# A change to a kernel

A Trainium2 kernel in raw Bass. Each change is traced through the code before it is run; then its result is given, and at the end why.

## The inputs

From the reference program:

~~~python
D_MODEL = 1024
BATCH = 1
SEQ = 256
DEPTH = 2
HEAD_DIM = 64
MEM_DIM = D_MODEL // 4
MEM_HEADS = MEM_DIM // HEAD_DIM
MEM_LEN = 256
FOX_DIM = D_MODEL - MEM_DIM
FOX_HEADS = FOX_DIM // HEAD_DIM
CONV_DIM = D_MODEL - MEM_DIM
CONV_WIDTH = 31
Q_BLOCK = 128
D_FF = ((8 * D_MODEL // 3 + 127) // 128) * 128
N_EXPERTS = 8
TOP_K = 2
EXPERT_FF = 7 * D_MODEL // 2
EXPERT_BLOCK = 128
N_FOX = (DEPTH + 1) // 2
N_CONV = DEPTH // 2
EPS = 1e-6
NEG_INF = -1e30
DEPTH_2 = 1
CHUNK = 64
N_DIFF_HEADS = 4
N_SB_HEADS = 8
DIFF_WIDTH = N_DIFF_HEADS * 2 * HEAD_DIM
SB_WIDTH = N_SB_HEADS * HEAD_DIM
MIX_WIDTH = DIFF_WIDTH + SB_WIDTH
IN_WIDTH = 3 * MIX_WIDTH
D_FF_2 = 4 * D_MODEL
ROPE_THETA = 10000.0
NORM_EPS = 1e-6
N_MOD = 6
_drawn_inputs = setup_inputs
def setup_inputs(seed=0):
    out = dict(first_inputs(seed))
    for name, value in second_inputs(seed + 1).items():
        if name != "x":
            out[name + "_2"] = value
    return out
def setup_inputs(seed=0):
    import zlib
    import numpy as np
    out = dict(_drawn_inputs(seed))
    spreads = {}
    factors = {'norm_mix': 3.631,
     'norm_mem': 8.0,
     'g_mq': 8.0,
     'g_mk': 8.0,
     'fox_g_q': 8.0,
     'fox_g_k': 7.895,
     'conv_b_in': 3.987,
     'conv_dw_b': 3.052,
     'conv_ln_g': 4.541,
     'conv_ln_b': 5.178,
     'ada_b_2': 3.416,
     'mix_norm_g_2': 8.0,
     'lambda_q1_2': 8.0,
     'lambda_k1_2': 8.0,
     'lambda_k2_2': 8.0,
     'diff_subln_g_2': 158.892,
     'ffn_norm_g_2': 18.603,
     'final_norm_g_2': 23.795}
    for name, (base, spread) in spreads.items():
        noise = np.random.default_rng([zlib.crc32(name.encode()), seed]).standard_normal(out[name].shape)
        drawn = base * np.exp(spread * noise) if base else spread * noise
        out[name] = __import__('jax').numpy.asarray(drawn.astype(out[name].dtype))
    for name, factor in factors.items():
        out[name] = (out[name] * factor).astype(out[name].dtype)
    return out
~~~

## The kernel

This version passes the check below. Parts that the changes do not touch are left out, as marked.

~~~python
from contextlib import ExitStack
import numpy as np
import concourse.bass as bass
from concourse import mybir
F32 = mybir.dt.float32
F32R = mybir.dt.float32r
I32 = mybir.dt.int32
U32 = mybir.dt.uint32
ALU = mybir.AluOpType
ACT = mybir.ActivationFunctionType
AX_X = mybir.AxisListType.X
P = 128
D = 1024
KT = D // P
T = 256
# ... lines 16 to 31 left out
def taps_beside_attention():
    left = {0: list(range(EARLY, TAPS)), 1: list(range(EARLY, TAPS)), 2: list(range(TAPS)), 3: list(range(SHARED, TAPS))}
    order = []
    while any(left.values()):
# ... lines 36 to 38 left out
        order.append((c, left[c].pop(0)))
# ... lines 40 to 43 left out
def taps_through(order, c):
    return max(n for n, (chunk, _) in enumerate(order) if chunk == c) + 1
# ... lines 46 to 117 left out
FF0_CH = FF0 // T
FF2_CH = FF2 // T
MOE_CH = EFF // 512
ADA_UNITS = 6 * D // T
def ffn_order(n, ins, out):
    order = []
    for c in range(n):
        order += [f"{name}{c}" for name in ins]
        if c:
            order.append(f"{out}{c - 1}")
    return order + [f"{out}{n - 1}"]
def with_modulation(order):
    out, n = [], 0
    for name in order:
        out.append(name)
# ... lines 133 to 138 left out
FF0_ORDER = with_modulation(ffn_order(FF0_CH, ("g", "u"), "d"))
# ... lines 140 to 143 left out
UNITS_B = ([f"{w}{j}" for j in range(2) for w in ("sq", "sk", "sv")] + [f"{w}{j}" for w in ("dk", "dq", "dv")
           for j in range(2)] + [f"wo{j}" for j in range(4)]
           + ffn_order(FF2_CH, ("a",), "b"))
UNITS = UNITS_A + UNITS_B
NUMBER = {name: n for n, name in enumerate(UNITS)}
SPLIT = [name for name in UNITS if not name.startswith("ada")]
POS = {name: p for p, name in enumerate(SPLIT)}
QK_UNITS = ["mk0", "mq0", "fq0", "fk0", "fq1", "fk1", "fq2", "fk2", "mk1", "mq1"]
FOX_UNITS = UNITS_A[:12]
FOX_STEP = {h: i for i, h in enumerate([*range(9, 17), *range(19, 23)])}
# ... lines 154 to 164 left out
MOE_BANK = {use: (b, len(uses), j) for b, uses in MOE_USES.items() for j, use in enumerate(uses)}
# ... lines 166 to 168 left out
    def add(self, name, bank, own_signal=False, own_drain=False):
# ... lines 170 to 175 left out
def build(nc, x_dram, mem_dram, c_dram, cst_dram, cols_dram, main_dram, moe_dram, out):
    ctx = ExitStack()
    with ctx:
# ... lines 179 to 181 left out
        def sem(name):
            if name not in sems:
                sems[name] = ctx.enter_context(nc.semaphore(name))
            return sems[name]
# ... lines 186 to 190 left out
        ah = sb("ah", [P, 2, 512], F32R)
        al = sb("al", [P, 2, 512], F32R)
        hT = sb("hT", [P, KT, T])
        big = sb("big", [P, 8192])
        sqz = sb("sqz", [P, 2048])
# ... lines 196 to 207 left out
        mod = sb("mod", [P, 48])
# ... lines 209 to 270 left out
        normed = view(0, KT, T, sqz)
        negc = rn[0:FOX_HEADS, :]
        GATES = 5
        def gate(h):
            at = 3 * P * (h % GATES)
            return sqz[:, at:at + 3 * P]
# ... lines 277 to 282 left out
        sb_b = view(0, 4, 3 * P, sqz)
        sub_q = view(0, 4, T, sqz)
        rope_sin = sqz[:, 1536:2048].rearrange("p (a b) -> p a b", a=2)
# ... lines 286 to 292 left out
        ps = ctx.enter_context(nc.psum_tensor("ps", [P, 8, 512], F32))
# ... lines 294 to 298 left out
        S = Sessions()
# ... lines 300 to 357 left out
        for c in range(FF0_CH):
# ... lines 359 to 368 left out
        for j, name in enumerate(CI_ORDER):
# ... lines 370 to 373 left out
        for j, c in enumerate(PE_CHUNKS):
# ... lines 375 to 428 left out
        for c in range(FF2_CH):
            product(f"a{c}", c % 4)
        for j in range(4):
            product(f"down2_{j}", 4 + j)
        S.add("nsum7", 0)
# ... lines 434 to 438 left out
        def fox_out(g):
            at = slice(T * g, T * g + T)
            return (flat(ah)[:, at], flat(al)[:, at]) if g < 4 else [t[:, maps[2 * g]["to"], :] for t in (xh, xl)]
        def fox_pv(g):
            return bank(f"pv{g}")[:, 0:T]
        def bank(name):
            return ps[:, S.at[name][0], :]
        def claim(pe, name):
            b, _, k = S.at[name]
            if k:
                pe.wait_ge(sem(f"drained{b}"), k)
        def wait_filled(eng, name):
            b, k, _ = S.at[name]
            eng.wait_ge(sem(f"filled{b}"), k)
        def wait_drained(eng, name):
            b, _, k = S.at[name]
            eng.wait_ge(sem(f"drained{b}"), k + 1)
        def filled(name):
            return sem(f"filled{S.at[name][0]}")
# ... lines 458 to 465 stand in the diff
                eng.wait_ge(sem("sq_added"), added[-1] + 1)
            else:
                eng.wait_ge(sem("norm_sq"), 4 * k + j + 1)
        def past_moe(count, nb):
            return count if nb is None else nb * MOE_UNITS + count
        def wait_done(eng, name, nb=None):
            eng.wait_ge(sem("unit_done"), past_moe(POS[name] + 1, nb))
        def wait_loaded(eng, n, nb=None):
            turns = 16 * (n // RAW + 1)
            eng.wait_ge(sem(f"ring_loaded{n % RAW}"), turns if nb is None else nb * (16 * MOE_UNITS // RAW) + turns)
        RAW_STREAM = {name: r for r, name in enumerate(
            ("mem0", "x", "ffn0", "mem1", "mix1", "ffn1", "mix2", "ffn2", "final"))}
        SPLIT_STREAM = {name: s for s, name in enumerate(("mem0", "x", "ffn0", "mem1", "mix1", "mix2", "ffn2"))}
        def wait_raw(eng, name, k=KT - 1):
            eng.wait_ge(sem("norm_raw"), KT * RAW_STREAM[name] + k + 1)
        def wait_hi(eng, name, k=KT - 1):
# ... lines 482 to 492 left out
        def _(sp):
            def load(n, nb=None):
                if n >= RAW:
# ... lines 496 to 498 left out
                    elif n >= U0 + RAW or n < U0:
# ... lines 500 to 512 left out
            sp.dma_start(flat(hT), x_dram).then_inc(sem("ld_x"), 16)
# ... lines 514 to 526 left out
            for j in range(MOE_UNITS):
                sp.wait_ge(sem("lo_ready"), POS0 + j - RAW + 1)
                load_expert(j, slice(0, 1))
# ... lines 530 to 551 left out
            for k in range(0, KT, 2):
                wait_raw(sp, "final", k + 1)
                sp.dma_start(out[:, T * k:T * (k + 2)], sqz[:, T * k:T * (k + 2)]).then_inc(sem("stored"), 16)
            sp.wait_ge(sem("stored"), 16 * KT // 2)
        @block.gpsimd
        def _(pool):
# ... lines 558 to 606 left out
            def hidden_lo(c, count):
                pool.wait_ge(sem("hid_hi"), count)
                pool.tensor_tensor(al[:, c % 2, :], sg[:, c % 2, :], ah[:, c % 2, :].bitcast(F32),
                                   ALU.subtract).then_inc(sem("hid_lo"), 1)
            for name in FF0_ORDER:
                if name[0] == "u":
                    hidden_lo(int(name[1:]), int(name[1:]) + 1)
                if name == f"u{FF0_CH - 1}":
# ... lines 615 to 674 left out
            for c in range(FF2_CH):
                hidden_lo(c, FF0_CH + c + 1)
        @block.scalar
        def _(act):
# ... lines 679 to 700 left out
            def square(src, dst, j):
                act.activation(dst[:, 512 * j:512 * j + 512], pair_of(src, j), ACT.Square).then_inc(sem("norm_sq"), 1)
# ... lines 703 to 719 left out
            def norm_hi_shifted(name, at):
                for k in range(KT):
                    wait_raw(act, name, k)
                    act.activation(xh[:, k, :], normed[:, k, :], ACT.Identity,
                                   bias=mod[:, at + k:at + k + 1]).then_inc(sem("norm_hi"), 1)
            def qk_square(k):
# ... lines 726 to 729 left out
                act.activation(qk_squares(k), bank(name).rearrange("p (a b) -> p a b", a=2),
                               ACT.Square).then_inc(sem("qk_sq"), 1)
# ... lines 732 to 745 left out
            for j in range(4):
                square(mem0, sqz, j)
# ... lines 748 to 752 left out
            for j in range(4):
                square(hT, x_sq, j)
# ... lines 755 to 772 left out
            def fox_step(i):
# ... lines 774 to 781 left out
                if i < n:
# ... lines 783 to 785 left out
                    for t, (lo, hi) in enumerate(((0, w0), (w0, w1))):
# ... lines 787 to 793 left out
            def slot(h):
# ... lines 795 to 798 left out
                else:
# ... lines 800 to 807 left out
                    elif FOX_UNITS[u - 1] in QK_UNITS:
# ... lines 809 to 821 left out
            def attention(rng, meanwhile=None, before=None):
                n, a0 = len(rng), rng[0]
                for i in range(n + PV_LAG + 1):
                    if before:
                        before(i)
                    if i < n:
# ... lines 828 to 830 left out
                        for t, (lo, hi) in enumerate(((0, w0), (w0, w1))):
# ... lines 832 to 852 left out
            for j in range(3):
                wait_drained(act, f"fo{j}")
                square(hT, sqz, j)
            split_after("fo2")
            wait_drained(act, "fo3")
            square(hT, sqz, 3)
# ... lines 859 to 863 left out
            def hidden_hi(c, name):
                wait_drained(act, name)
                act.activation(ah[:, c % 2, :], sg[:, c % 2, :], ACT.Copy).then_inc(sem("hid_hi"), 1)
            for name in ffn_order(FF0_CH, ("g", "u"), "d"):
                c = int(name[1:])
                if name[0] == "g":
                    wait_done(act, name)
                    if c >= 2:
                        act.wait_ge(sem("hid_lo"), c - 1)
# ... lines 873 to 876 left out
                if name == f"u{FF0_CH - 1}":
# ... lines 878 to 880 left out
            for j in range(4):
                wait_drained(act, f"down0_{j}")
                square(hT, sqz, j)
# ... lines 884 to 901 left out
            for n, name in enumerate(CI_ORDER):
# ... lines 903 to 922 left out
                elif n == 1:
# ... lines 924 to 941 left out
            for c in range(CT):
                act.wait_ge(sem("ln_centred"), c + 1)
                act.activation(sqz[:, T * c:T * c + T], cacc[:, c, :], ACT.Square).then_inc(sem("ln_sq"), 1)
# ... lines 945 to 961 left out
            for j in range(4):
                wait_drained(act, f"co{j}")
                square(hT, sq4, j)
            for k in range(KT):
                act.activation(normed[:, k, :], hT[:, k, :], ACT.Copy,
# ... lines 967 to 982 left out
            def block_units(first, end, past, beyond=True):
# ... lines 984 to 988 left out
                def turned_hi(c):
                    b, per, use = MOE_BANK[f"T{c}"]
                    act.wait_ge(sem(f"moe_filled{b}"), past(per) + use + 1)
                    act.activation(ah[:, c % 2, :], ps[:, b, :], ACT.Copy).then_inc(sem("moe_hid_hi"), 1)
# ... lines 993 to 1023 left out
            for j in range(4):
                wait_drained(act, f"scat{j}")
                square(hT, sqz, j)
# ... lines 1027 to 1030 left out
            def taken(name):
# ... lines 1032 to 1035 left out
                elif kind == "sk":
# ... lines 1037 to 1041 left out
                elif kind in ("sv", "dv"):
# ... lines 1043 to 1064 left out
            def sb_hi(g):
                act.wait_ge(sem("sb_pv"), 2 * (g + 1))
                act.activation(ah[:, g // 2, T * (g % 2):T * (g % 2) + T], bank(f"sbo{g}")[:, 0:T],
# ... lines 1068 to 1080 left out
            def sub_square(q):
                wait_drained(act, f"pv{diff_maps[0] // 2 + q}")
                act.activation(sub_q[:, q, :], qT[:, q, :], ACT.Square).then_inc(sem("sub_sq"), 1)
# ... lines 1084 to 1090 left out
            def beside_diff(i):
# ... lines 1092 to 1094 left out
                elif i == 9:
                    sub_sd(0)
                    sub_square(1)
                elif i == 11:
# ... lines 1099 to 1110 left out
            wait_drained(act, "wo0")
            square(hT, sqz, 0)
            wait_done(act, "wo1", nb)
            split_after("wo1", nb)
            for j in (1, 2):
                wait_drained(act, f"wo{j}")
                square(hT, sqz, j)
            split_after("wo2", nb)
            wait_drained(act, "wo3")
            square(hT, sqz, 3)
            norm_sd_by_token(6)
            norm_hi_shifted("ffn2", 24)
            split_after("wo3", nb)
            for name in ffn_order(FF2_CH, ("a",), "b"):
                c = int(name[1:])
                split_after(name, nb)
# ... lines 1127 to 1135 stand in the diff
            mm = nc.tensor.matmul
            def exact(out_, left, right, start, stop, **kw):
                (lh, ll), (rh, rl) = left, right
                mm(out_, lh, rh, start=start, stop=False, **kw)
                mm(out_, lh, rl, start=False, stop=False, **kw)
                return mm(out_, ll, rh, start=False, stop=stop, **kw)
            def weights(name, k, nb=None):
                pe.wait_ge(sem("lo_ready"), past_moe(POS[name] + 1, nb))
                s = POS[name] % SPL
                return [w[:, s, :].rearrange("p (k n) -> p k n", k=k) for w in (wh, wl)]
            def turn(name, pieces):
                claim(pe, name)
                for at, src in pieces:
                    ins = pe.transpose(bank(name)[:, at:at + P], src, ident)
                ins.then_inc(filled(name), 1)
            def norm_sum(k, src=sqz):
                claim(pe, f"nsum{k}")
                for j in range(KT):
                    if j % 2 == 0:
                        pe.wait_ge(sem("norm_sq"), 4 * k + j // 2 + 1)
                    ins = mm(bank(f"nsum{k}")[:, 0:T], ones, src[:, T * j:T * j + T], start=(j == 0), stop=(j == KT - 1))
                ins.then_inc(filled(f"nsum{k}"), 1)
            def add_by_token(k, c, src, first=0, last=KT - 1):
                for t in range(TT):
                    at = T * c + P * t
                    ins = mm(bank(f"nsum{k}")[:, t:t + 1], src[:, at:at + P], ones[:, 0:1], start=(c == first and t == 0),
                             stop=(c == last), skip_group_check=True)
                return ins
            def norm_sum_by_token(k, idle):
                claim(pe, f"nsum{k}")
                pairs = SUM_PAIRS[k]
                for j in pairs:
                    squares_in(pe, k, j)
# ... lines 1169 to 1183 stand in the diff
                for a in range(2):
                    for t in range(TT):
                        at = 4 * a + 2 * t
                        ins = mm(bank(f"qsum{k}")[:, at:at + 2], qk_squares(k)[:, a, P * t:P * t + P],
                                 headones[:, 0:P:HD], start=True, stop=True, skip_group_check=True)
                ins.then_inc(filled(f"qsum{k}"), 1)
            def head_spread(k):
                pe.wait_ge(sem("qk_rms"), k + 1)
                claim(pe, f"qrms{k}")
                for a in range(2):
                    for t in range(TT):
                        at, to = 4 * a + 2 * t, T * a + P * t
                        ins = pe.transpose(bank(f"qrms{k}")[:, to:to + P],
                                           rq_by_head[:, at:at + 2, :].rearrange("p a b -> p (a b)"), ident)
                ins.then_inc(filled(f"qrms{k}"), 1)
            def by_channels(name, nb=None, ready=None, half_done=None):
                h, l = weights(name, KT, nb)
                claim(pe, name)
                steps = [(t, k) for k in range(KT) for t in range(2)] if ready else [(t, k) for t in range(2) for k in range(KT)]
                for t, k in steps:
                    if ready and t == 0:
                        ready(k)
                    c = slice(P * t, P * t + P)
                    ins = exact(bank(name)[:, T * t:T * t + T], (h[:, k, c], l[:, k, c]), (xh[:, k, :], xl[:, k, :]),
                                k == 0 and (t == 0 or not ready), k == KT - 1, skip_group_check=bool(ready))
# ... lines 1209 to 1213 left out
            def by_tokens(name, nb=None, half_done=None):
                h, l = weights(name, KT, nb)
                claim(pe, name)
                for t in range(TT):
                    for k in range(KT):
                        c = slice(P * t, P * t + P)
                        ins = exact(bank(name)[:, T * t:T * t + T], (xh[:, k, c], xl[:, k, c]), (h[:, k, :], l[:, k, :]),
# ... lines 1221 to 1224 left out
            def by_heads(name, w, n, stream):
                claim(pe, name)
# ... lines 1227 to 1229 left out
                ins.then_inc(filled(name), 1)
            def down(name, acc, c, last, count, nb=None, pair_done=None):
                if c == 0:
                    for j in range(4):
                        claim(pe, f"{acc}{j}")
                h, l = weights(name, 2, nb)
                pe.wait_ge(sem("hid_lo"), count)
                a = [t[:, c % 2, :].rearrange("p (k n) -> p k n", k=2) for t in (ah, al)]
                for o in range(KT):
                    for k in range(2):
                        n = slice(P * o, P * o + P)
                        ins = exact(bank(f"{acc}{o // 2}")[:, T * (o % 2):T * (o % 2) + T], (h[:, k, n], l[:, k, n]),
                                    (a[0][:, k, :], a[1][:, k, :]), c == 0 and k == 0 and o % 2 == 0,
                                    c == last and k == 1, skip_group_check=True)
                    if pair_done and o in (1, 3, 5):
                        ins.then_inc(sem(pair_done), 1)
                ins.then_inc(sem("unit_done"), 1)
            def keep_running(name, n):
                claim(pe, name)
                for _ in range(n):
                    pe.transpose(bank(name)[:, 0:P], ident, ident)
            claim(pe, "idle_start")
# ... lines 1252 to 1256 left out
            keep_running("idle_mem0", 16)
# ... lines 1258 to 1260 left out
            claim(pe, "lam")
            mm(bank("lam")[:, 0:2], ones, lam[:, 0:2], start=True, stop=True).then_inc(filled("lam"), 1)
# ... lines 1263 to 1266 left out
            claim(pe, "flT")
# ... lines 1268 to 1270 left out
            ins.then_inc(filled("flT"), 1)
            by_channels("mq0", ready=arriving("x"))
            head_spread(0)
            def fox_step(i):
                n = len(fox_maps)
                if i < n:
# ... lines 1277 to 1285 left out
                    claim(pe, f"sc{a}")
                    for t, (at, nk) in enumerate(((0, T), (T, T)) if full else ((0, P), (P, T))):
                        ins = mm(s[:, at:at + nk], m["q"][:, P * t:P * t + P], m["k"][:, 0:nk], start=True, stop=True)
                    ins.then_inc(filled(f"sc{a}"), 1)
                if 0 <= i - T_LAG < n:
# ... lines 1291 to 1293 left out
                    turn(f"pT{a}", [(P * c, att_p[:, a % 3, P * o:P * o + P]) for c, o in enumerate(order)])
                if 0 <= i - PV_LAG < n:
# ... lines 1296 to 1299 left out
                    if a % 2 == 0:
                        claim(pe, f"pv{g}")
# ... lines 1302 to 1304 left out
                    mm(o, m["v"][0], pT[:, 0:T], start=True, stop=False, skip_group_check=True)
                    if m["kind"] == "mem":
                        ins = mm(o, m["v"][1], pT[:, T:2 * T], start=False, stop=True, skip_group_check=True)
                    else:
                        ins = mm(o[:, P:T], m["v"][1], pT[:, T:T + P], start=False, stop=True, skip_group_check=True)
                    ins.then_inc(sem("att_pv"), 1)
            def fo_piece(j, k):
                h, l = weights(f"fo{j}", KT)
                g = k - 6 if k >= 6 else k + 2
                wait_drained(pe, f"pv{g}")
                if k == 6:
                    claim(pe, f"fo{j}")
                for t in range(2):
                    c = slice(P * t, P * t + P)
                    ins = exact(bank(f"fo{j}")[:, T * t:T * t + T], (h[:, k, c], l[:, k, c]), fox_out(g),
                                k == 6 and t == 0, k == 5, skip_group_check=True)
                if k == 5:
                    ins.then_inc(sem("unit_done"), 1)
            def slot(h):
# ... lines 1324 to 1329 left out
                if h == 7:
                    pe.wait_ge(sem("ld_cst_rest"), 16)
                    pe.wait_ge(sem("fox_logf"), 1)
                    claim(pe, "cum")
# ... lines 1334 to 1340 left out
                    mm(cum[:, T + FOX_HEADS:T + 2 * FOX_HEADS], tri, lf[:, 1, :], start=False,
                       stop=True).then_inc(filled("cum"), 1)
# ... lines 1343 to 1357 left out
            def attention(rng, meanwhile=None):
                n, a0 = len(rng), rng[0]
                for i in range(n + PV_LAG):
                    if i < n:
# ... lines 1362 to 1364 left out
                        claim(pe, f"sc{a}")
                        for t, (at, nk) in enumerate(((0, T), (T, T)) if full else ((0, P), (P, T))):
                            ins = mm(s[:, at:at + nk], m["q"][:, P * t:P * t + P], m["k"][:, 0:nk],
                                     start=True, stop=True)
                        ins.then_inc(filled(f"sc{a}"), 1)
                    if 0 <= i - T_LAG < n:
# ... lines 1371 to 1373 left out
                        turn(f"pT{a}", [(P * c, att_p[:, a % 3, P * o:P * o + P]) for c, o in enumerate(order)])
                    if 0 <= i - PV_LAG < n:
                        a = a0 + i - PV_LAG
                        m, g = maps[a], a // 2
                        if a % 2 == 0:
                            claim(pe, f"pv{g}")
# ... lines 1380 to 1384 left out
                        mm(o[:, 0:T], m["v"][0], pT[:, 0:T], start=not second, stop=False, skip_group_check=True)
                        if m["kind"] == "mem":
                            ins = mm(o[:, 0:T], m["v"][1], pT[:, T:2 * T], start=False, stop=last,
                                     skip_group_check=True)
                        else:
                            ins = mm(o[:, P:T], m["v"][1], pT[:, T:T + P], start=False, stop=last,
                                     skip_group_check=True)
# ... lines 1392 to 1394 left out
            norm_sum_by_token(2, "idle_ffn0")
            for name in ffn_order(FF0_CH, ("g", "u"), "d"):
                c = int(name[1:])
                if name[0] == "d":
                    down(name, "down0_", c, FF0_CH - 1, c + 1)
                else:
                    by_channels(name, ready=arriving("ffn0") if name == "g0" else None)
            def norm_sum_of_added(k):
                claim(pe, f"nsum{k}")
                squares_in(pe, k, 0)
                for c in range(2):
                    ins = mm(bank(f"nsum{k}")[:, 0:T], ones, sqz[:, T * c:T * c + T], start=(c == 0), stop=(c == 1))
                ins.then_inc(filled(f"nsum{k}"), 1)
# ... lines 1408 to 1411 left out
            for name in CI_ORDER:
# ... lines 1413 to 1416 left out
                elif name == "ci3":
                    head_spread(9)
            def convolve(first, last):
                for n in range(first, last):
                    c, tap = PE_CONV[n]
                    if tap == 0:
                        pe.wait_ge(sem("glu"), 2 if c == 3 else 3)
                        claim(pe, f"conv{c}")
# ... lines 1425 to 1430 left out
            def co_part(name, k0, outs, rows=None):
                h, l = weights(name, 2)
                first, last = name == "co0", name == "co3"
                steps = [(o, k) for o in outs for k in range(2)] if rows is None else [(o, k) for k in rows for o in outs]
                for o, k in steps:
                    n = slice(P * o, P * o + P)
                    ins = exact(bank(f"co{o // 2}")[:, T * (o % 2):T * (o % 2) + T], (h[:, k, n], l[:, k, n]),
                                (xh[:, k0 + k, :], xl[:, k0 + k, :]), first and k == 0 and o % 2 == 0,
                                last and k == 1, skip_group_check=True)
# ... lines 1440 to 1442 left out
            def lnvar(cs):
                for c in cs:
                    pe.wait_ge(sem("ln_sq"), c + 1)
                    for t in range(TT):
                        at = T * c + P * t
                        ins = mm(bank("lnvar")[:, t:t + 1], sqz[:, at:at + P], ones[:, 0:1], start=(c == 0 and t == 0),
                                 stop=(c == CT - 1), skip_group_check=True)
                return ins
            claim(pe, "lnsum")
# ... lines 1452 to 1457 left out
            ins.then_inc(filled("lnsum"), 1)
            for g in range(mem_maps[0] // 2, mem_maps[0] // 2 + 2):
                wait_drained(pe, f"pv{g}")
            for j in range(4):
                claim(pe, f"co{j}")
            co_part("co0", CT, range(0, 2))
            claim(pe, "lnvar")
            lnvar(range(0, 3))
            lnvar(range(3, CT)).then_inc(filled("lnvar"), 1)
            co_part("co0", CT, range(2, 4))
            pe.wait_ge(sem("ln_root"), 1)
            claim(pe, "lnspread")
            for t in range(TT):
                ins = pe.transpose(bank("lnspread")[:, P * t:P * t + P], rcol[:, t:t + 1].broadcast_to([P, P]), ident)
            ins.then_inc(filled("lnspread"), 1)
# ... lines 1473 to 1483 left out
            def router_pair(j):
                if j == 0:
                    claim(pe, "router")
                    pe.wait_ge(sem("router_gained"), 1)
                wait_drained(pe, f"co{j}")
                for k in (2 * j, 2 * j + 1):
                    for t in range(TT):
                        ins = mm(bank("router")[:, E * t:E * t + E], hT[:, k, P * t:P * t + P], router_w[:, k, :],
                                 start=(k == 0 and t == 0), stop=(k == KT - 1), skip_group_check=True)
                if j == KT // 2 - 1:
                    ins.then_inc(filled("router"), 1)
            for j in range(4):
                router_pair(j)
            claim(pe, "nsum4")
            pe.wait_ge(sem("squares_added"), 3)
            for c in range(2):
                for t in range(TT):
                    at = T * c + P * t
                    ins = mm(bank("nsum4")[:, t:t + 1], sq4[:, at:at + P], ones[:, 0:1], start=(c == 0 and t == 0),
                             stop=(c == 1), skip_group_check=True)
            ins.then_inc(filled("nsum4"), 1)
# ... lines 1505 to 1511 left out
            claim(pe, "mcum")
            b = bank("mcum")
            M = plan_f[:, 0, 0:TT * E]
            mm(b[:, 0:2 * E], tri, M, start=True, stop=False, skip_group_check=True)
            mm(b[:, E:3 * E].rearrange("p (a b) -> p a b", a=2), ones,
               M[:, 0:E].unsqueeze(1).broadcast_to([P, 2, E]), start=False, stop=False, skip_group_check=True)
            mm(b[:, 2 * E:3 * E], ones, M[:, E:2 * E], start=False, stop=True,
               skip_group_check=True).then_inc(filled("mcum"), 1)
# ... lines 1520 to 1528 left out
            for j in range(2):
                claim(pe, f"gather{j}")
                gather(bank(f"gather{j}"), j).then_inc(filled(f"gather{j}"), 1)
# ... lines 1532 to 1536 left out
            def scatter(j):
                claim(pe, f"scat{j}")
                for c in range(2):
                    o = 2 * j + c
                    ins = mm(bank(f"scat{j}")[:, T * c:T * c + T], y_tok[:, P * o:P * o + P], scat, start=True, stop=True,
                             skip_group_check=True)
                ins.then_inc(filled(f"scat{j}"), 1)
            for b in (0, 1, 2, 3, 6, 7):
                pe.wait_ge(sem(f"drained{b}"), before_moe[b])
            with pe.Fori(0, nb) as i:
# ... lines 1547 to 1569 left out
                for j, (kind, c, half) in enumerate(MOE_ORDER):
# ... lines 1571 to 1573 left out
                    if kind in "gu":
                        b = 2 * (c % 2) + (kind == "u")
                        w = unit(j, 4)
                        for k in range(4):
                            x = [t[:, 4 * half + k, :] for t in (xgh, xgl)]
                            ins = exact(ps[:, b, :], x, (w[0][:, k, :], w[1][:, k, :]), half == 0 and k == 0,
                                        half == 1 and k == 3)
                    else:
# ... lines 1582 to 1588 left out
                        for k in range(2):
                            s = slice(P * (2 * half + k), P * (2 * half + k) + P)
                            for o in range(2):
                                n = slice(512 * o, 512 * o + 512)
                                ins = exact(ps[:, 4 + o, :], (ah[:, c % 2, s], al[:, c % 2, s]),
# ... lines 1594 to 1614 left out
            norm_sum_by_token(5, "idle_mix2")
            def sb_scores(g):
                for name in (f"sq{g // 2}", f"sk{g // 2}"):
                    wait_drained(pe, name)
                for i in pair(g):
                    s, k, q = bank(f"sbs{i}"), kz[:, 8 + i, :], qT[:, 4 + i // 2, :]
                    claim(pe, f"sbs{i}")
                    mm(s[:, 0:T], k[:, 0:P], q, start=True, stop=True)
                    mm(s[:, T:T + P], k[:, P:T], q[:, P:T], start=True, stop=True).then_inc(filled(f"sbs{i}"), 1)
            def sb_suffix(g):
                for i in pair(g):
                    x, m = bank(f"sbx{i}"), sb_m[:, i % 2, :]
                    claim(pe, f"sbx{i}")
                    pe.wait_ge(sem("sb_masked"), 2 * (i + 1))
                    mm(x[:, 0:T], sufx, m[:, 0:T], start=True, stop=False, skip_group_check=True)
                    mm(x[:, P:T], ones, m[:, T:T + P], start=False, stop=True, skip_group_check=True)
                    mm(x[:, T:T + P], sufx, m[:, T:T + P], start=True, stop=True,
                       skip_group_check=True).then_inc(filled(f"sbx{i}"), 1)
            def sb_out(g):
                wait_drained(pe, f"sv{g // 2}")
                claim(pe, f"sbo{g}")
                for i in pair(g):
# ... lines 1637 to 1639 left out
                    mm(o[:, 0:T], v[0], sb_a[:, i % 2, 0:T], start=True, stop=False, skip_group_check=True)
                    mm(o[:, P:T], v[1], sb_a[:, i % 2, T:T + P], start=False, stop=True,
                       skip_group_check=True).then_inc(sem("sb_pv"), 1)
            def beside(h):
# ... lines 1644 to 1650 left out
                if h in ROT_AT:
                    r = ROT_AT[h]
                    wait_drained(pe, ROPED[r])
                    claim(pe, f"rot{r}")
                    mm(bank(f"rot{r}"), rot, att_pT[:, r % 2, :], start=True, stop=True).then_inc(filled(f"rot{r}"), 1)
            for j, name in enumerate(WIN):
# ... lines 1657 to 1661 left out
            def sub_sum(q):
                pe.wait_ge(sem("sub_sq"), q + 1)
                claim(pe, f"sub{q}")
                for t in range(TT):
                    ins = mm(bank(f"sub{q}")[:, t:t + 1], sub_q[:, q, P * t:P * t + P], ones[:, 0:1], start=True, stop=True)
                ins.then_inc(filled(f"sub{q}"), 1)
            def sub_spread(q):
                pe.wait_ge(sem("sub_rms"), q + 1)
                claim(pe, f"subr{q}")
# ... lines 1671 to 1673 left out
                ins.then_inc(filled(f"subr{q}"), 1)
            def wo_part(name, rows, halves=range(2), first=False):
                h, l = weights(name, KT, nb)
                if first and halves[0] == 0:
                    claim(pe, name)
                for t in halves:
                    for k in rows:
# ... lines 1681 to 1683 left out
                        else:
                            g = k - DIFF_PAIRS
                            wait_drained(pe, f"sbo{g}")
                            x = [a[:, g // 2, T * (g % 2):T * (g % 2) + T] for a in (ah, al)]
                        c = slice(P * t, P * t + P)
                        ins = exact(bank(name)[:, T * t:T * t + T], (h[:, k, c], l[:, k, c]), x,
                                    first and t == 0 and k == rows[0], k == DIFF_PAIRS - 1, skip_group_check=True)
                return ins
            DIFF_ROWS, SB_ROWS = range(DIFF_PAIRS), range(DIFF_PAIRS, KT)
            def beside_diff(i):
                if i in (1, 2):
                    wo_part("wo0", SB_ROWS, (i - 1,), first=True)
                elif i == 8:
                    sub_sum(0)
                elif i == 9:
                    wo_part("wo1", SB_ROWS, (0,), first=True)
                elif i == 10:
                    wo_part("wo1", SB_ROWS, (1,), first=True)
                    sub_spread(0)
                    sub_sum(1)
            pe.wait_ge(sem("rope_done"), rope_count(4))
            for name in ("dv0", "dv1"):
                wait_drained(pe, name)
            attention(diff_maps, beside_diff)
            sub_sum(2)
            wo_part("wo2", SB_ROWS, (0,), first=True)
            sub_spread(1)
            sub_spread(2)
            sub_sum(3)
            wo_part("wo2", SB_ROWS, (1,), first=True)
            sub_spread(3)
            for name in ("wo0", "wo1", "wo2"):
# ... lines 1716 to 1728 stand in the diff
            step = [0]
            def link(ins):
                step[0] += 1
                ins.then_inc(sem("dve_step"), 1)
                dve.wait_ge(sem("dve_step"), step[0])
            def stt(out_, in0, scalar, in1, op0, op1):
                return V.scalar_tensor_tensor(out=out_, in0=in0, scalar=scalar, in1=in1, op0=op0, op1=op1)
            def col(at):
                return cols[:, at:at + 1]
            def rest(out_, whole, leading):
                return V.tensor_tensor(out_, whole, leading.bitcast(F32), ALU.subtract)
            def split_lo(p, nb=None):
                n = NUMBER[SPLIT[p]]
                dve.wait_ge(sem("hi_ready"), past_moe(p + 1, nb))
                rest(wl[:, p % SPL, :], raw[:, n % RAW, :], wh[:, p % SPL, :]).then_inc(sem("lo_ready"), 1)
            def split_after(name, nb=None):
# ... lines 1745 to 1765 left out
            def norm_raw(src, gain, scale, dst=normed):
                for k in range(KT):
                    stt(dst[:, k, :], src[:, k, :], gain[:, k:k + 1], scale, ALU.mult,
# ... lines 1769 to 1773 left out
            def norm_split(name, src, gain, scale, dst=normed):
                for k in range(KT + 2):
                    if k < KT:
                        stt(dst[:, k, :], src[:, k, :], gain[:, k:k + 1], scale, ALU.mult,
# ... lines 1778 to 1781 left out
            def norm_shifted(name, gain, scale, at):
                for k in range(KT + 2):
                    if k < KT:
                        stt(normed[:, k, :], hT[:, k, :], gain[:, k:k + 1], scale, ALU.mult,
                            ALU.mult).then_inc(sem("norm_raw"), 1)
                    if k >= 2:
                        t = k - 2
                        wait_hi(dve, name, t)
                        stt(xl[:, t, :], normed[:, t, :], mod[:, at + t:at + t + 1], xh[:, t, :].bitcast(F32), ALU.add,
# ... lines 1791 to 1796 left out
            def qk_scale(name, outs):
# ... lines 1798 to 1801 left out
                for dst, lo, hi, gain in outs:
                    ins = stt(dst, heads[lo:hi, :, :], gain[lo:hi, :], r2[lo:hi, :, :], ALU.mult, ALU.mult)
# ... lines 1804 to 1819 left out
            norm_raw(hT, gains(V_MIX), rn[:, :])
# ... lines 1821 to 1830 left out
            stt(lsf[:, 1, :, :], lsf[:, 0, :, :], -1.0, lsf[:, 0, :, :], ALU.mult,
                ALU.min).then_inc(sem("fox_negabs"), 1)
            dve.wait_ge(sem("fox_log1p"), 1)
            stt(lsf[:, 0, :, :], lsf[:, 0, :, :], 0.0, lsf[:, 1, :, :], ALU.min,
# ... lines 1835 to 1838 left out
            def fox_scale(name):
# ... lines 1840 to 1842 left out
                elif name[1] == "q":
# ... lines 1844 to 1852 left out
            def fox_step(i):
# ... lines 1854 to 1856 left out
                if i < n:
# ... lines 1858 to 1862 left out
                    if m["kind"] == "fox":
# ... lines 1864 to 1866 left out
                        stt(p[:, 0:P], s[:, 0:P], c0, gate(h)[:, 0:P], ALU.add, ALU.add)
                        stt(p[:, P:3 * P], s[:, P:3 * P], c1, gate(h)[:, P:3 * P], ALU.add,
# ... lines 1869 to 1874 left out
                    for t, (lo, hi) in enumerate(((0, w0), (w0, w1))):
# ... lines 1876 to 1881 left out
            def slot(h):
# ... lines 1883 to 1890 left out
                elif h < 2 * len(FOX_UNITS) - 1:
# ... lines 1892 to 1905 left out
            def attention(rng, meanwhile=None, beside=None):
                n, a0 = len(rng), rng[0]
                for i in range(n + PV_LAG + 1):
                    if i < n:
# ... lines 1910 to 1924 left out
                        for t, (lo, hi) in enumerate(((0, w0), (w0, w1))):
# ... lines 1926 to 1948 left out
            def add_squares(k, j):
                n = SQ_ADDS.index((k, j))
                dve.wait_ge(sem("norm_sq"), 4 * k + j + 1)
                if j > 1:
                    dve.wait_ge(sem("sq_added"), n)
                V.tensor_tensor(sqz[:, 0:512], sqz[:, 0:512], sqz[:, 512 * j:512 * j + 512],
                                ALU.add).then_inc(sem("sq_added"), 1)
            def residual(name, j):
                h2 = pair_of(hT, j)
# ... lines 1958 to 1963 left out
            add_squares(2, 1)
            add_squares(2, 2)
# ... lines 1966 to 1968 left out
            norm_split("ffn0", hT, gains(V_FFN), norm_rms_by_token(2))
            split_after("fo3")
            def modulation(j):
# ... lines 1972 to 1976 left out
                for o in range(2):
                    ins = V.scalar_tensor_tensor(out=w[:, o, :], in0=w[:, o, :], scalar=1.0, in1=c_row, op0=ALU.mult,
                                                 op1=ALU.mult, accum_out=mod[:, 2 * j + o:2 * j + o + 1])
                ins.then_inc(sem("ada_done"), 1)
            for name in ffn_order(FF0_CH, ("g", "u"), "d"):
# ... lines 1982 to 1995 left out
            for j in range(4):
                wait_done(dve, f"d{FF0_CH - 1}")
                residual(f"down0_{j}", j)
            for j in (1, 2, 3):
                add_squares(3, j)
            norm_rms(3, rn)
            norm_split("mix1", hT, gains(V_MIX + 8), rn[:, :])
            dve.wait_ge(sem("ada_done"), ADA_UNITS)
            link(V.tensor_tensor(mod[:, :], mod[:, :], cols[:, V_ADA:V_ADA + 48], ALU.add))
            stt(gs[:, 0, :], mod[:, 8:16], 1.0, gains(V_MIX2), ALU.add, ALU.mult)
            stt(gs[:, 1, :], mod[:, 32:40], 1.0, gains(V_FFN2), ALU.add, ALU.mult).then_inc(sem("gs_ready"), 1)
# ... lines 2007 to 2020 left out
            def convolve(first, last):
                for n in range(first, last):
# ... lines 2023 to 2027 left out
                    else:
# ... lines 2029 to 2032 left out
                        ins = stt(cacc[:, c, :], u, w, cacc[:, c, :], ALU.mult, ALU.add)
# ... lines 2034 to 2061 left out
            for c in range(CT):
                ins = stt(cacc[:, c, :], bank("lnsum")[:, 0:T], -1.0 / CONV, cacc[:, c, :], ALU.mult, ALU.add)
# ... lines 2064 to 2084 left out
            for j in (1, 2, 3):
                dve.wait_ge(sem("norm_sq"), 4 * 4 + j + 1)
# ... lines 2087 to 2114 left out
            link(stt(lt8[:, :, 0:E], cnt.unsqueeze(1).broadcast_to([P, E, E]), float(CAP),
# ... lines 2116 to 2123 left out
            link(stt(two(9), two(1), float(CAP), plan_f[:, 5, 0:E].unsqueeze(1).broadcast_to([P, TT, E]), ALU.is_ge,
                     ALU.mult))
            link(stt(plan_f[:, 10, :], plan_f[:, 9, :], float(CAP), pos, ALU.mult, ALU.add))
# ... lines 2127 to 2136 left out
            link(stt(plan_f[:, 15, 0:E], plan_f[:, 5, 0:E], float(1 - E), ei, ALU.add, ALU.add))
# ... lines 2138 to 2164 left out
            with dve.Fori(0, nb) as i:
# ... lines 2166 to 2169 left out
                def turned_lo(c):
                    b = MOE_BANK[f"T{c}"][0]
                    dve.wait_ge(sem("moe_hid_hi"), i * MOE_CH + c + 1)
                    rest(al[:, c % 2, :], ps[:, b, :], ah[:, c % 2, :]).then_inc(sem(f"moe_drained{b}"), 1)
                split_next(-1)
                for j, (kind, c, half) in enumerate(MOE_ORDER):
# ... lines 2176 to 2206 left out
            def rope(r):
# ... lines 2208 to 2214 left out
                stt(plain, plain, scale, cos2, ALU.mult, ALU.mult)
                stt(rope_sin, bank(f"rot{r}").rearrange("p (a b) -> p a b", a=2), scale, sin2, ALU.mult,
# ... lines 2217 to 2233 left out
            def sb_costs(g):
                for i in pair(g):
# ... lines 2236 to 2238 left out
                    stt(sb_m[:, i % 2, :], bank(f"sbs{i}")[:, 0:3 * P], 0.0, sb_l[i % 4], ALU.max,
                        ALU.add).then_inc(sem("sb_m"), 1)
                for i in pair(g):
                    if i >= 4:
                        dve.wait_ge(sem("sb_exp"), i - 3)
                    stt(sb_b[:, i % 4, :], bank(f"sbs{i}")[:, 0:3 * P], 0.0, sb_l[i % 4], ALU.min,
# ... lines 2245 to 2251 left out
            def sb_rest(g):
                dve.wait_ge(sem("sb_hi"), g + 1)
                at = slice(T * (g % 2), T * (g % 2) + T)
                rest(al[:, g // 2, at], bank(f"sbo{g}")[:, 0:T], ah[:, g // 2, at]).then_inc(drained(f"sbo{g}"), 1)
# ... lines 2256 to 2289 left out
            def sub_scale(q):
                wait_filled(dve, f"subr{q}")
                stt(qT[:, q, :], qT[:, q, :], lam[:, 7:8], bank(f"subr{q}")[:, 0:T], ALU.mult,
# ... lines 2293 to 2296 left out
            def beside_diff(i):
                if i == 0:
                    sb_rest(SB_PAIRS - 1)
                elif i == 8:
                    split_after(WIN[11], nb)
                elif i == 9:
                    sub_recip(0)
                elif i == 11:
# ... lines 2305 to 2316 left out
            def gated_residual(name, j, at):
                for t in range(2):
                    o = 2 * j + t
                    ins = stt(hT[:, o, :], bank(name)[:, T * t:T * t + T], mod[:, at + o:at + o + 1], hT[:, o, :],
                              ALU.mult, ALU.add)
                ins.then_inc(drained(name), 1)
            for j in range(3):
                wait_done(dve, f"wo{j}", nb)
                gated_residual(f"wo{j}", j, 16)
                if j == 0:
                    split_after("wo0", nb)
            split_after("wo1", nb)
            add_squares(6, 1)
            add_squares(6, 2)
            wait_done(dve, "wo3", nb)
            gated_residual("wo3", 3, 16)
            split_after("wo2", nb)
            norm_shifted("ffn2", gs[:, 1, :], norm_rms_by_token(6), 24)
            split_after("wo3", nb)
            for name in ffn_order(FF2_CH, ("a",), "b"):
                c = int(name[1:])
                if name[0] == "a":
                    wait_done(dve, name, nb)
                    if c >= 2:
                        dve.wait_ge(sem("hid_lo"), FF0_CH + c - 1)
# ... lines 2342 to 2353 stand in the diff
def units_by_columns(w):
    return w.reshape(KT, P, -1, T).transpose(2, 1, 0, 3).reshape(-1, P, UW)
def units_by_rows(w):
    return w.reshape(-1, 2, P, D).transpose(0, 2, 1, 3).reshape(-1, P, UW)
def main_units(A):
    fox, kv, win = A["fox_w_in"][0], A["w_mem_kv"], A["w_in_2"][0]
    by_name = {}
    def put(prefixes, units):
        per = len(units) // len(prefixes)
        for p, prefix in enumerate(prefixes):
            for j in range(per):
                by_name[f"{prefix}{j}"] = units[p * per + j]
    for layer in range(2):
        by_name[f"mk{layer}"], by_name[f"mv{layer}"] = units_by_columns(kv[layer])
    by_name["mq0"], = units_by_columns(fox[:, 3 * FOX + FOX_HEADS:])
    put(("fq", "fk", "fv"), units_by_columns(fox[:, :3 * FOX]))
    put(("fo",), units_by_columns(A["fox_w_out"][0]))
# ... lines 2371 to 2383 left out
def moe_units(A):
    out = np.empty((E, MOE_UNITS, P, UW), np.float32)
    up = {"g": A["moe_w_gate"][0], "u": A["moe_w_up"][0]}
    for j, (kind, c, half) in enumerate(MOE_ORDER):
# ... lines 2388 to 2415 left out
def kernel(**inputs):
# ... lines 2417 to 2424 left out
    for name, a in arrays.items():
        arrays[name] = np.ascontiguousarray(a)
        drams.append(nc.dram_tensor(name, a.shape, F32, kind="ExternalInput").ap())
# ... lines 2428 to 2432 left out
~~~

## The check

Each version is built for the chip and then run in the instruction-level simulator with its race detector on. The run must end, and the outputs must be finite and agree with the reference within bounds. A version can fail by a data race, a semaphore race, a deadlock, NaN or inf, wrong values, a read of memory that it has not written, or a refusal by the build. The simulator fills memory that was never written with NaN and refuses most reads of bytes that still belong to an earlier tile.

## Change 1, to the kernel above

~~~diff
--- before.py
+++ after.py
@@ -458,8 +458,8 @@
         def drained(name):
             return sem(f"drained{S.at[name][0]}")
         BY_TOKEN = (2, 4, 5, 6, 7)
-        SQ_ADDS = [(2, 1), (2, 2), (3, 1), (3, 2), (3, 3), (6, 1), (6, 2), (7, 1)]
-        SUM_PAIRS = {2: (0, 3), 5: (0, 1, 2, 3), 6: (0, 3), 7: (0, 2, 3)}
+        SQ_ADDS = [(2, 1), (2, 2), (3, 1), (3, 2), (3, 3), (6, 1), (6, 2), (7, 1), (7, 2)]
+        SUM_PAIRS = {2: (0, 3), 5: (0, 1, 2, 3), 6: (0, 3)}
         def squares_in(eng, k, j):
             added = [n for n, (norm, _) in enumerate(SQ_ADDS) if norm == k]
             if j == 0 and added:
@@ -1127,9 +1127,12 @@
                 if name[0] == "a":
                     hidden_hi(c, name)
             warm(ACT.Sqrt)
-            for j in range(4):
-                wait_drained(act, f"down2_{j}")
+            for j in range(3):
+                act.wait_ge(sem("final_tile"), 2 * j + 2)
                 square(hT, sqz, j)
+            for o in (KT - 2, KT - 1):
+                act.wait_ge(sem("final_tile"), o + 1)
+                act.activation(sqz[:, T * o:T * o + T], hT[:, o, :], ACT.Square).then_inc(sem("norm_sq"), 1)
             norm_sd_by_token(7)
         @block.tensor
         def _(pe):
@@ -1169,15 +1172,15 @@
                     for c in (2 * j, 2 * j + 1):
                         ins = add_by_token(k, c, sqz, 2 * pairs[0], 2 * pairs[-1] + 1)
                 ins.then_inc(filled(f"nsum{k}"), 1)
-                if idle:
-                    keep_running(idle, 2)
+                keep_running(idle, 2)
+                spread_roots(k)
+                keep_running(idle, 12)
+            def spread_roots(k):
                 pe.wait_ge(sem("rms"), BY_TOKEN.index(k) + 1)
                 claim(pe, f"nrms{k}")
                 for t in range(TT):
                     ins = pe.transpose(bank(f"nrms{k}")[:, P * t:P * t + P], rcol[:, t:t + 1].broadcast_to([P, P]), ident)
                 ins.then_inc(filled(f"nrms{k}"), 1)
-                if idle:
-                    keep_running(idle, 12)
             def head_sum(k):
                 pe.wait_ge(sem("qk_sq"), k + 1)
                 claim(pe, f"qsum{k}")
@@ -1716,13 +1719,38 @@
                 wo_part(name, DIFF_ROWS).then_inc(sem("unit_done"), 1)
             wo_part("wo3", (*SB_ROWS, *DIFF_ROWS), first=True).then_inc(sem("unit_done"), 1)
             norm_sum_by_token(6, "idle_ffn2")
+            def last_downs():
+                units = [f"b{FF2_CH - 2}", f"b{FF2_CH - 1}"]
+                sides = []
+                for name in units:
+                    c = int(name[1:])
+                    h, l = weights(name, 2, nb)
+                    pe.wait_ge(sem("hid_lo"), FF0_CH + c + 1)
+                    sides.append((h, l, *[t[:, c % 2, :].rearrange("p (k n) -> p k n", k=2) for t in (ah, al)]))
+                for o in range(KT):
+                    n = slice(P * o, P * o + P)
+                    for u, (h, l, xa, xb) in enumerate(sides):
+                        for k in range(2):
+                            ins = exact(bank(f"down2_{o // 2}")[:, T * (o % 2):T * (o % 2) + T], (h[:, k, n], l[:, k, n]),
+                                        (xa[:, k, :], xb[:, k, :]), False, u == 1 and k == 1, skip_group_check=True)
+                    ins.then_inc(sem("last_tile"), 1)
             for name in ffn_order(FF2_CH, ("a",), "b"):
                 c = int(name[1:])
                 if name[0] == "b":
-                    down(name, "down2_", c, FF2_CH - 1, FF0_CH + c + 1, nb, "last_pair" if c == FF2_CH - 1 else None)
+                    if c < FF2_CH - 2:
+                        down(name, "down2_", c, FF2_CH - 1, FF0_CH + c + 1, nb)
+                    elif c == FF2_CH - 1:
+                        last_downs()
                 else:
                     by_channels(name, nb, arriving("ffn2") if name == "a0" else None)
-            norm_sum_by_token(7, None)
+            claim(pe, "nsum7")
+            pe.wait_ge(sem("sq_folded"), 1)
+            add_by_token(7, 0, sqz, 0, KT - 1)
+            for o in (KT - 2, KT - 1):
+                pe.wait_ge(sem("norm_sq"), 4 * 7 + o - 2)
+                ins = add_by_token(7, o, sqz, 0, KT - 1)
+            ins.then_inc(filled("nsum7"), 1)
+            spread_roots(7)
         @block.vector
         def _(dve):
             V = nc.vector
@@ -2342,12 +2370,16 @@
                     link(V.tensor_scalar(sg[:, c % 2, :], bank(name), 0.0, None, ALU.max))
                     V.tensor_tensor(sg[:, c % 2, :], sg[:, c % 2, :], bank(name), ALU.mult).then_inc(drained(name), 1)
                 split_after(name, nb)
-            for j in range(3):
-                dve.wait_ge(sem("last_pair"), j + 1)
-                gated_residual(f"down2_{j}", j, 40)
-            add_squares(7, 1)
-            wait_done(dve, f"b{FF2_CH - 1}", nb)
-            gated_residual("down2_3", 3, 40)
+            for o in range(KT):
+                dve.wait_ge(sem("last_tile"), o + 1)
+                stt(hT[:, o, :], bank(f"down2_{o // 2}")[:, T * (o % 2):T * (o % 2) + T], mod[:, 40 + o:41 + o], hT[:, o, :],
+                    ALU.mult, ALU.add).then_inc(sem("final_tile"), 1)
+                if o == 4:
+                    add_squares(7, 1)
+                elif o == 6:
+                    add_squares(7, 2)
+                    dve.wait_ge(sem("sq_added"), len(SQ_ADDS))
+                    V.tensor_tensor(sqz[:, 0:T], sqz[:, 0:T], sqz[:, T:2 * T], ALU.add).then_inc(sem("sq_folded"), 1)
             norm_raw(hT, gains(V_FIN2), norm_rms_by_token(7))
 def rope_count(j):
     return 2 * min(j, 2) + max(0, j - 2)
~~~

### Trace

1. The hunks in order.
   - `SQ_ADDS` gains (7, 2), and `SUM_PAIRS` loses key 7.
   - The scalar tail waits on `final_tile` instead of `drained` of down2_j. It squares three pairs, then tiles 6 and 7 singly, into `sqz`, on `norm_sq`.
   - `norm_sum_by_token` always uses `idle`. The transposes move into `spread_roots`.
   - `last_downs` merges b14 and b15 (banks 4 to 7) and signals `last_tile`. nsum7 (bank 0) is fed by one folded tile plus tiles 6 and 7.
   - The vector tail does eight per-tile residuals on `hT`, signals `final_tile`, does two pair adds, and folds on `sq_folded`.

2. Constants. `D_FF_2 = 4 * D_MODEL` = 4096, so with T = 256 `FF2_CH` is 16, if FF2 is D_FF_2. `SQ_ADDS.index((7, 1))` stays 7, (7, 2) is 8, and the length is 9. Earlier indices are unchanged. Who still needs `SUM_PAIRS[7]`? The only printed reader is `pairs = SUM_PAIRS[k]` in `norm_sum_by_token`, whose printed calls are now 2, 5 and 6, each with an idle name. `spread_roots` is defined after that function but before its first call at norm 2, so the closure resolves. For k = 2, 5 and 6 the instruction sequence is the same as before.

3. The order of the last units. `ffn_order(16, ("a",), "b")` ends a14, b13, a15, b14, b15. In the new loop b13 (c = 13 < 14) goes through `down`, a15 through `by_channels`, b14 does nothing, and b15 calls `last_downs`. Nothing stands between b14 and b15, so b14's work moves only within the tail.
   - Hidden slots: 14 % 2 = 0 and 15 % 2 = 1, so `ah`/`al` hold both chunks. Slot 1 was last read by b13, which precedes a15 on PE. `hidden_hi` for chunk 15 follows `wait_drained(act, name)` for a15, and that follows a15's completion. b13's reads are therefore over.
   - `hid_lo` waits are FF0_CH + 15 and FF0_CH + 16. Pool's last `hidden_lo` calls wait `hid_hi` at those counts and raise `hid_lo` to them. Neither needs b14 done.

4. Weight slots. `s = POS[name] % SPL` gives consecutive positions different slots for any SPL of at least 2. The value of SPL and the body of `split_after` are left out. With N split units, b15 is at N - 1, and a split ring of depth 2 or more needs at most a15 (N - 3) finished before b15 is written. The order list places a15 before `last_downs`.

5. `unit_done`. `down` increments it per unit; `last_downs` never does. Who waits for b14 or b15? The one printed waiter, `wait_done(dve, f"b{FF2_CH - 1}", nb)`, is removed. `wait_done(dve, "a15")` needs past_moe(N - 2), reached by every unit through a15. No printed wait asks for the two missing increments.

6. `drained` of banks 4 to 7. `gated_residual` gave `drained(name)` for each down2_j; the new `stt` gives `final_tile`. The waits that went with it, `wait_drained(act, f"down2_{j}")`, are removed. The later claims are nsum7, on bank 0 by `S.add("nsum7", 0)`, and nrms7, whose bank is in a left-out line. Bank 0's history ends in the `a` units, whose `drained` still comes from the printed multiply. For nrms7 no printed line shows trouble.

7. Accumulation. `start` is False throughout `last_downs`. The bits were set in chunk 0, where `down` starts at k = 0 on even o and the odd half overwrites cleared bits. Chunks 1 to 13 accumulate. For each o the two units add 2 × 2 `exact` calls of three matmuls, and `stop` falls on u = 1, k = 1. Each output tile receives b14 and b15 once. `last_tile` reaches 8.

8. Does the vector read of `bank(f"down2_{o // 2}")` meet a PE write? For o = 0, `dve.wait_ge(sem("last_tile"), 1)` follows the final matmul into bank 4, columns 0:256. PE then writes bank 4, columns 256:512, for o = 1, while DVE reads the first half. The bytes are disjoint, and the semaphore orders every read after the last write of its own bytes. The two engines can nevertheless use one bank and the same quadrants together. The Trainium skill's PSUM page says such overlap raises PSUM_COLLISION on silicon even for disjoint columns. The old `last_pair`, at o = 1, 3, 5, kept the reader one bank behind. This hazard recurs for o = 2, 4, 6. In byte order there is no race; as a bank conflict it stays open. `by_channels` and `by_tokens` carry a `half_done` argument beside a loop that fills one bank in two halves, but its use is left out and closes nothing.

9. Scalar and vector handshake. `norm_sq` stands at 28 before norm 7. Squares j = 0, 1, 2 wait `final_tile` 2, 4, 6 and give 29, 30, 31. Tiles 6 and 7 wait 7 and 8 and give 32 and 33.
   - At o = 4, `add_squares(7, 1)` waits 30, which needs `final_tile` 4, already issued.
   - At o = 6, `add_squares(7, 2)` waits 31, needing `final_tile` 6. Its `sq_added` wait is n = 8, met by the add of (7, 1), and so orders the same-engine read after write. The wait for `len(SQ_ADDS)` = 9 precedes the fold.
   - No cycle: scalar never waits on the fold, and o = 7 follows on vector.

10. Values. After the adds `sqz[:, 0:256]` holds tiles 0 + 2 + 4 and `sqz[:, 256:512]` holds 1 + 3 + 5; the fold gives all six. PE adds this as c = 0 after `sq_folded` 1. It then waits 4·7 + 6 - 2 = 32 and 4·7 + 7 - 2 = 33 for tiles 6 and 7. `start` is true only for c = 0, t = 0; column 1 finds its bit clear and overwrites. `stop` is at c = 7. The sum is complete, and ones and divisor are unchanged.

11. Reuse of `sqz` and `hT`. `norm_raw` overwrites all of `sqz` only after the result of `norm_rms_by_token(7)`. That chain passes through `filled("nsum7")`, given by the last PE matmul, which followed the fold and both single squares. Scalar's first square into `sqz` waits `final_tile` 2, behind the FFN's a units, which consumed the normalised data. Vector reads of `hT` in `norm_raw` come after scalar saw `final_tile` 8, so the in-place writes have completed.

12. Operands. Each `stt` has one PSUM input, with `hT` and the `mod[:, 40 + o:41 + o]` column in SBUF; 47 is the last column of 48. `V.tensor_tensor` for the fold writes exactly over in0. Three semaphore names come and one goes, each new one with one incrementing engine.

13. Weighing. Counts, sums, buffer turns and semaphores agree in the printed lines. The riskiest new access is the vector read of half a down2 bank while PE fills the other half. `dve.wait_ge(sem("last_tile"), o + 1)` closes it for bytes but not for bank use. The next risk is the bank of nrms7 after the removed `drained` increments. The expectation is a pass, with a bank conflict as the leading alternative.

Verdict before the run: it passes the check (chance of passing: 60 in 100).

### Result

The version failed with a data race.

~~~text
PsumBankConflict: PSUM bank conflict (core 0): DVE READ(ps) and the earlier PE WRITE(ps) both use PSUM bank 4, partitions 0-31, and nothing orders them: the earlier instruction is PE instruction #10216 and engine DVE is only synchronized with PE instructions through #10204.
Prior Instruction I-10847 :  PE Matmult out=[dt.float32@ps_set+2304:[[4096, 128], [1, 256]]] in=[dt.float32r@ah_set+768:[[1024, 128], [1, 256]], dt.float32r@wl_set+3200:[[6144, 128], [1, 128]]] start_tensor_calc=False stop_tensor_calc=True tile_size=(128, 128) tile_position=(0, 0)  update:S[last_tile]++1
Current Instruction I-12832 : DVE TensorScalarPtr wait:S[last_tile]>=1 out=[dt.float32@hT_set:[[2048, 128], [1, 256]]] in=[dt.float32@ps_set+2048:[[4096, 128], [1, 256]], dt.float32@mod_set+40:[[48, 128], [1, 1]], dt.float32@hT_set:[[2048, 128], [1, 256]]] op0=AluOpType.mult reverse0=False op1=AluOpType.add reverse1=False apply_transpose=False is_tensor_scalar_addr=False is_scalar_tensor_tensor=True is_tensor_tensor_scan=False negate_second_output=False  update:S[final_tile]++1
~~~

## Trying a fix

Step 8 found it. DVE I-12832 reads ps+2048, bank 4, after `last_tile` 1; PE I-10847 writes ps+2304, the same bank's other half, for o = 1. PE is synchronized only through #10204, twelve matmuls before #10216. Banks 5 to 7 repeat the slip; each read needs both halves filled.

~~~diff
--- before.py
+++ after.py
@@ -2372,5 +2372,5 @@
                 split_after(name, nb)
             for o in range(KT):
-                dve.wait_ge(sem("last_tile"), o + 1)
+                dve.wait_ge(sem("last_tile"), 2 * (o // 2) + 2)
                 stt(hT[:, o, :], bank(f"down2_{o // 2}")[:, T * (o % 2):T * (o % 2) + T], mod[:, 40 + o:41 + o], hT[:, o, :],
                     ALU.mult, ALU.add).then_inc(sem("final_tile"), 1)
~~~

The waits become 2, 2, 4, 4, 6, 6, 8, 8, so PE has finished both halves of a down2 bank before DVE reads either, and it goes on in another bank. `last_tile` still reaches 8 and PE waits for no `final_tile` inside `last_downs`, so no cycle appears. The per-tile residuals and the fold stay. What remains is nrms7: its bank is left out, and were it one of 4 to 7, its claim would likely lack `drained` increments. Chance of passing: 85 in 100.

The patched version passed the check.

The run confirms that waiting for both halves closes the conflict in banks 4 to 7, and that the nrms7 claim, a risk resting on a left-out line, does not block; the patched version was not run on a chip. The patch cures the fault. It gives up only the overlap of each even tile's residual with PE's filling of the other half; the merged units, `final_tile` signals and fold stay. The try says that PE is synchronized only through #10204; in the message it is DVE that is synchronized with PE's instructions only through #10204.

## Why change 1 failed

The deciding rule is by bank and quadrant, not by byte, in the check's message as on the Trainium skill's PSUM page. Before the change, `if pair_done and o in (1, 3, 5)` signalled only after both halves of a bank, and `wait_done(dve, f"b{FF2_CH - 1}", nb)` covered the last bank.

A chip would be harmed when the accesses overlap: the page reports PSUM_COLLISION for a TensorE write against a VectorE read, with wrong data read.

The trace in hindsight. Step 8 had the fault: PE writes bank 4, columns 256:512, "while DVE reads the first half". It cited the page's rule, then wrote "In byte order there is no race; as a bank conflict it stays open". Step 13 carried that forward as an alternative and expected a pass. The unchecked assumption was that the detector compares only bytes, although the page demands guarding by bank and the check's list of failures does not limit a data race to shared bytes. Step 8 also noted that the old `last_pair` "kept the reader one bank behind" and did not draw the conclusion.

Step 8's list of recurrences, o = 2, 4, 6, is right. The counts of steps 9 and 10 hold: `norm_sq` 28 to 33, `sq_added` 9, the fold of tiles 0 to 5. Step 13 ranked the bank of nrms7 as a second risk, which the patched version leaves as it was and passes.

To carry over. When a change makes the signal from TensorE to a PSUM reader finer, check that each read is ordered against every TensorE write to that bank in the same quadrants: it must come after the earlier writes, and the later ones must wait for it. Where TensorE does not wait for the reader, as here, the signal has to come after the last of the writes that could overlap the read. Disjoint columns do not separate the engines.
